# A change to a kernel

A Trainium2 kernel in Tile. Each change is traced through the code before it is run; then its result is given, and at the end why.

## The reference

~~~python
import math
import jax, jax.numpy as jnp
from jax import lax
import numpy as np
D_MODEL = 1024
BATCH = 1
SEQ = 1024
DEPTH = 1
D_BRANCH = D_MODEL
N_BRANCH = 3
CONV_K = 31
HGRN_HEAD = 128
HGRN_HEADS = D_BRANCH // HGRN_HEAD
HGRN_CHUNK = 64
FOX_HEAD = 64
FOX_HEADS = D_BRANCH // FOX_HEAD
Q_BLOCK = 128
EPS = 1e-6
SPLIT_SIZES = (D_BRANCH, D_BRANCH, D_BRANCH,
               D_BRANCH, D_BRANCH, D_BRANCH, D_BRANCH,
               D_BRANCH, D_BRANCH, D_BRANCH, D_BRANCH, FOX_HEADS,
               N_BRANCH * D_MODEL)
N_IN = sum(SPLIT_SIZES)
kernel_name = 'hybrid_conv_hgrn2_fox_gated'
def rms_norm(x, g):
    xf = x.astype(jnp.float32)
    y = xf * lax.rsqrt(jnp.mean(xf * xf, axis=-1, keepdims=True) + EPS)
    return (y * g.astype(jnp.float32)).astype(x.dtype)
def layer_norm(x, g, b):
    xf = x.astype(jnp.float32)
    mu = jnp.mean(xf, axis=-1, keepdims=True)
    var = jnp.mean(jnp.square(xf - mu), axis=-1, keepdims=True)
    y = (xf - mu) * lax.rsqrt(var + EPS)
    return (y * g.astype(jnp.float32) + b.astype(jnp.float32)).astype(x.dtype)
def conformer_conv(val, glu_gate, conv_w, conv_b, ln_g, ln_b):
    u = val * jax.nn.sigmoid(glu_gate)
    y = lax.conv_general_dilated(
        u, conv_w[:, None, :].astype(u.dtype), window_strides=(1,),
        padding=[(CONV_K - 1, 0)],
        dimension_numbers=('NWC', 'WIO', 'NWC'),
        feature_group_count=D_BRANCH) + conv_b
    return jax.nn.silu(layer_norm(y, ln_g, ln_b))
def hgrn2(q, f_pre, i, lb, norm_g):
    B, S, _ = q.shape
    H, Dh, C = HGRN_HEADS, HGRN_HEAD, HGRN_CHUNK
    nc = S // C
    f32 = jnp.float32
    qf = jax.nn.silu(q.astype(f32))
    z = f_pre.astype(f32)
    lbf = lb.astype(f32)
    f = lbf + (1.0 - lbf) * jax.nn.sigmoid(z)
    k = 1.0 - f
    log_f = jnp.logaddexp(jnp.log(lbf), jnp.log1p(-lbf) + jax.nn.log_sigmoid(z))
    v = i.astype(f32)
    def to_chunks(t):
        return t.reshape(B, nc, C, H, Dh).transpose(1, 0, 3, 2, 4)
    causal = jnp.tril(jnp.ones((C, C), dtype=bool))
    def step(state, xs):
        qc, kc, vc, gc = xs
        b = jnp.cumsum(gc, axis=2)
        diff = b[:, :, :, None, :] - b[:, :, None, :, :]
        decay = jnp.exp(jnp.where(causal[:, :, None], diff, -jnp.inf))
        scores = jnp.einsum('bhtd,bhsd,bhtsd->bhts', qc, kc, decay)
        o = (jnp.einsum('bhts,bhsv->bhtv', scores, vc)
             + jnp.einsum('bhtd,bhdv->bhtv', qc * jnp.exp(b), state))
        b_last = b[:, :, -1:, :]
        new_state = (jnp.exp(b_last[:, :, 0, :])[..., None] * state
                     + jnp.einsum('bhsd,bhsv->bhdv', kc * jnp.exp(b_last - b), vc))
        return new_state, o
    s0 = jnp.zeros((B, H, Dh, Dh), f32)
    _, o = lax.scan(step, s0, (to_chunks(qf), to_chunks(k), to_chunks(v), to_chunks(log_f)))
    o = o.transpose(1, 0, 3, 2, 4).reshape(B, S, H, Dh)
    o = o * lax.rsqrt(jnp.mean(o * o, axis=-1, keepdims=True) + EPS)
    o = o * norm_g.astype(f32).reshape(H, Dh)
    return o.reshape(B, S, D_BRANCH).astype(q.dtype)
def forgetting_attention(q, k, v, f_logit, qn_g, kn_g):
    B, S, _ = q.shape
    H, Dh = FOX_HEADS, FOX_HEAD
    f32 = jnp.float32
    qh = rms_norm(q.reshape(B, S, H, Dh), qn_g).transpose(0, 2, 1, 3)
    kh = rms_norm(k.reshape(B, S, H, Dh), kn_g).transpose(0, 2, 1, 3)
    vh = v.reshape(B, S, H, Dh).transpose(0, 2, 1, 3)
    F = jnp.cumsum(jax.nn.log_sigmoid(f_logit.astype(f32)), axis=1).transpose(0, 2, 1)
    nb = S // Q_BLOCK
    q_blocks = qh.reshape(B, H, nb, Q_BLOCK, Dh).transpose(2, 0, 1, 3, 4)
    F_blocks = F.reshape(B, H, nb, Q_BLOCK).transpose(2, 0, 1, 3)
    key_pos = jnp.arange(S)
    scale = 1.0 / math.sqrt(Dh)
    def block(args):
        qb, Fb, blk = args
        logits = jnp.einsum('bhqd,bhkd->bhqk', qb, kh).astype(f32) * scale
        logits = logits + Fb[..., None] - F[:, :, None, :]
        q_pos = blk * Q_BLOCK + jnp.arange(Q_BLOCK)
        logits = jnp.where(key_pos[None, :] <= q_pos[:, None], logits, -jnp.inf)
        p = jax.nn.softmax(logits, axis=-1).astype(vh.dtype)
        return jnp.einsum('bhqk,bhkd->bhqd', p, vh)
    out = lax.map(block, (q_blocks, F_blocks, jnp.arange(nb)))
    return out.transpose(1, 0, 3, 2, 4).reshape(B, S, D_BRANCH)
def setup_inputs(seed: int = 0) -> dict:
    key = jax.random.key(seed)
    ks = jax.random.split(key, 15)
    nrm = jax.random.normal
    return {
        'x': nrm(ks[0], (BATCH, SEQ, D_MODEL), jnp.float32),
        'norm_g': 1.0 + 0.02 * nrm(ks[1], (DEPTH, D_MODEL), jnp.float32),
        'w_in': nrm(ks[2], (DEPTH, D_MODEL, N_IN), jnp.float32) * D_MODEL ** -0.5,
        'conv_w': nrm(ks[3], (DEPTH, CONV_K, D_BRANCH), jnp.float32) * CONV_K ** -0.5,
        'conv_b': 0.02 * nrm(ks[4], (DEPTH, D_BRANCH), jnp.float32),
        'conv_ln_g': 1.0 + 0.02 * nrm(ks[5], (DEPTH, D_BRANCH), jnp.float32),
        'conv_ln_b': 0.02 * nrm(ks[6], (DEPTH, D_BRANCH), jnp.float32),
        'hgrn_lb_logits': 0.5 * nrm(ks[7], (DEPTH, D_BRANCH), jnp.float32),
        'hgrn_norm_g': 1.0 + 0.02 * nrm(ks[8], (DEPTH, D_BRANCH), jnp.float32),
        'fox_f_bias': 2.0 + 0.1 * nrm(ks[9], (DEPTH, FOX_HEADS), jnp.float32),
        'fox_qn_g': 1.0 + 0.02 * nrm(ks[10], (DEPTH, FOX_HEAD), jnp.float32),
        'fox_kn_g': 1.0 + 0.02 * nrm(ks[11], (DEPTH, FOX_HEAD), jnp.float32),
        'w_branch': nrm(ks[12], (DEPTH, N_BRANCH, D_BRANCH, D_MODEL), jnp.float32) * D_BRANCH ** -0.5,
        'w_out': nrm(ks[13], (DEPTH, D_MODEL, D_MODEL), jnp.float32) * (0.5 * D_MODEL ** -0.5),
    }
def reference(x, norm_g, w_in, conv_w, conv_b, conv_ln_g, conv_ln_b, hgrn_lb_logits,
              hgrn_norm_g, fox_f_bias, fox_qn_g, fox_kn_g, w_branch, w_out):
    B, S, _ = x.shape
    split_points = np.cumsum(SPLIT_SIZES)[:-1].tolist()
    p = jax.nn.softmax(hgrn_lb_logits.astype(jnp.float32), axis=0)
    cum = jnp.cumsum(p, axis=0)
    lower_bounds = cum - cum[0:1]
    for l in range(DEPTH):
        h = rms_norm(x, norm_g[l])
        proj = jnp.einsum('bsd,dn->bsn', h, w_in[l])
        (a_val, a_glu, a_gate, b_q, b_f, b_i, b_gate,
         c_q, c_k, c_v, c_gate, c_f, merge) = jnp.split(proj, split_points, axis=-1)
        ya = conformer_conv(a_val, a_glu, conv_w[l], conv_b[l], conv_ln_g[l], conv_ln_b[l]) * jax.nn.silu(a_gate)
        yb = hgrn2(b_q, b_f, b_i, lower_bounds[l], hgrn_norm_g[l]) * jax.nn.silu(b_gate)
        yc = forgetting_attention(c_q, c_k, c_v, c_f + fox_f_bias[l], fox_qn_g[l], fox_kn_g[l]) * jax.nn.silu(c_gate)
        branches = jnp.stack([ya, yb, yc], axis=2)
        branch_d = jnp.einsum('bskc,kcd->bskd', branches, w_branch[l])
        gates = jax.nn.sigmoid(merge.reshape(B, S, N_BRANCH, D_MODEL))
        mixed = jnp.sum(gates * branch_d, axis=2)
        x = x + jnp.einsum('bsd,de->bse', mixed, w_out[l])
    return x
_drawn_inputs = setup_inputs
def setup_inputs(seed=0):
    import zlib
    import numpy as np
    out = dict(_drawn_inputs(seed))
    spreads = {}
    factors = {'norm_g': 8.0,
     'conv_b': 32.439,
     'conv_ln_g': 48.739,
     'conv_ln_b': 48.325,
     'hgrn_norm_g': 37.629,
     'fox_f_bias': 8.0,
     'fox_qn_g': 8.0,
     'fox_kn_g': 8.0}
    for name, (base, spread) in spreads.items():
        noise = np.random.default_rng([zlib.crc32(name.encode()), seed]).standard_normal(out[name].shape)
        drawn = base * np.exp(spread * noise) if base else spread * noise
        out[name] = __import__('jax').numpy.asarray(drawn.astype(out[name].dtype))
    for name, factor in factors.items():
        out[name] = (out[name] * factor).astype(out[name].dtype)
    return out
~~~

## The kernel

This version passes the check below. Parts that the changes do not touch are left out, as marked.

~~~python
from contextlib import ExitStack
import concourse.bass as bass
import concourse.bass_isa as bass_isa
import concourse.tile as tile
from concourse import mybir
from concourse.masks import make_identity
F32 = mybir.dt.float32
F32R = mybir.dt.float32r
BF16 = mybir.dt.bfloat16
UI32 = mybir.dt.uint32
AF = mybir.ActivationFunctionType
ALU = mybir.AluOpType
PSUM = bass.MemoryType.PSUM
DRAM = bass.MemoryType.DRAM
RMAX = bass_isa.ReduceOp.max
P = 128
S = 1024
H2 = 512
KT = 8
EPS = 1e-6
NEG = -1e30
FW = 1056
NF1, NF2 = 10, 7
RES = 5
HP = 300
NLB = 3
NWARM = 16
class Free:
    def __init__(self):
        self.late, self.early, self.is_early = [], [], set()
    def add(self, pool, n, name, early):
        for i in range(n):
            t = pool.tile([P, FW], F32, name=f"{name}{i}")
            if early:
                self.early.append(t)
                self.is_early.add(id(t))
            else:
                self.late.append(t)
    def n(self, late=False):
        return len(self.late) + (0 if late else len(self.early))
    def get(self, late=False):
        return self.early.pop(0) if self.early and not late else self.late.pop(0)
    def put(self, *ts):
        for t in ts:
            (self.early if id(t) in self.is_early else self.late).append(t)
class Co:
    def __init__(self, gen, name):
        self.gen, self.name = gen, name
        self.last = 0.0
        self.ready = 0.0
        self.cond = None
        self.dve = False
class Sched:
    MARGIN = 1500.0
    def __init__(self, nc):
        self.nc = nc
        self.t = {"pe": 0.0, "act": 0.0, "dve": 0.0, "pool": 0.0}
        self.cos = []
        self.cur = None
        self.lin = None
        self.table = "-"
    def use(self, e, ns):
        c = self.cur
        s = max(self.t[e], c.last)
        self.t[e] = c.last = s + ns
    def mm(self, out, lhsT, rhs, start, stop, ns):
        if self.cur is self.lin:
            self.t["pe"] += ns
            self.cur.last = self.t["pe"]
        else:
            self.use("pe", ns)
        self.nc.tensor.matmul(out, lhsT=lhsT, rhs=rhs, start=start, stop=stop)
    def tr(self, out, in_, ident):
        self.use("pe", 110)
        self.nc.tensor.transpose(out, in_, ident)
    def act(self, out, in_, func, **kw):
        ns = 0.833 * in_.free_size() + 100 + 93 * (len(kw) > 0)
        want = {AF.Exp: "e", AF.Ln: "l", AF.Sigmoid: "s", AF.Tanh: "es"}.get(func)
        if want is not None and self.table not in want:
            self.table = want[0]
            ns += 1283
        self.use("act", ns)
        return self.nc.scalar.activation(out, in_, func, **kw)
    def tt(self, out, a, b, op):
        self.use("dve", 1.04 * out.free_size() + 65)
        self.nc.vector.tensor_tensor(out=out, in0=a, in1=b, op=op)
    def stt(self, out, a, s, b, op0, op1):
        self.use("dve", 1.04 * out.free_size() + 65)
        self.nc.vector.scalar_tensor_tensor(out=out, in0=a, scalar=s, in1=b, op0=op0, op1=op1)
    def ts(self, out, a, s1, s2, op0, op1):
        self.use("dve", 0.6 * out.free_size() + 65)
        self.nc.vector.tensor_scalar(out=out, in0=a, scalar1=s1, scalar2=s2, op0=op0, op1=op1)
    def cp(self, out, in_):
        self.use("dve", 0.6 * out.free_size() + 65)
        self.nc.vector.tensor_copy(out, in_)
    def pred(self, out, mask, data):
        self.use("dve", 1.04 * out.free_size() + 90)
        self.nc.vector.copy_predicated(out, mask, data)
    def start(self, gen, name, dve=False):
        c = Co(gen, name)
        c.dve = dve
        c.last = c.ready = self.cur.last if self.cur is not None else 0.0
        self.cos.append(c)
        return c
    def resume(self, c):
        self.cur = c
        if c is not self.lin:
            c.last = max(c.last, 0.0)
        try:
# ... lines 110 to 118 left out
        return True
    def run(self, lin):
        self.lin = Co(lin, "lin")
        linlive = True
        while linlive or self.cos:
            pe = self.t["pe"]
            pick = None
            for c in self.cos:
                if c.cond is not None and not c.cond():
                    continue
                if c.dve:
                    if self.t["dve"] > pe + 1500 or c.ready > pe + 2000:
                        continue
                elif c.ready > pe:
                    continue
                pick = c
                break
            if pick is not None:
                if not self.resume(pick):
                    self.cos.remove(pick)
                continue
            if linlive and (self.lin.cond is None or self.lin.cond()):
                linlive = self.resume(self.lin)
                continue
            rest = [c.ready if not c.dve else max(c.ready - 2000, self.t["dve"] - 1500)
                    for c in self.cos if c.cond is None or c.cond()]
            if not rest:
                raise RuntimeError("stuck: " + ", ".join(c.name for c in self.cos))
            self.t["pe"] = max(pe + 50, min(rest))
def build(tc, x, norm_g, w_in, conv_w, conv_b, ln_g, ln_b, hgrn_g, f_bias, qn_g, kn_g,
          w_branch, w_out, out, dbg=None):
    nc = tc.nc
    sc = Sched(nc)
# ... lines 152 to 157 left out
    const = ctx.enter_context(tc.tile_pool(name="const", bufs=1))
    wpool = ctx.enter_context(tc.tile_pool(name="wpool", bufs=2))
    f1pool = ctx.enter_context(tc.tile_pool(name="f1", bufs=1))
    psum = ctx.enter_context(tc.tile_pool(name="psum", bufs=2, space=PSUM))
    dram = ctx.enter_context(tc.tile_pool(name="dram", bufs=1, space=DRAM))
    hctx = ExitStack()
    hpool = hctx.enter_context(tc.tile_pool(name="hpool", bufs=1, side="right"))
    p1ctx = ExitStack()
    banks = [psum.tile([P, H2], F32, name=f"bank{i}", bufs=1) for i in range(8)]
    lbanks, xbanks = banks[:NLB], banks[NLB:]
    def ps_lin():
        lbanks.append(lbanks.pop(0))
        return lbanks[-1]
    def bget(n):
        if len(xbanks) < n:
            yield lambda: len(xbanks) >= n
        return [xbanks.pop(0) for _ in range(n)]
    def bput(*ts):
        xbanks.extend(ts)
    ident = const.tile([P, P], F32, name="ident")
    make_identity(nc, ident)
    identb = const.tile([P, P], BF16, name="identb")
    nc.vector.tensor_copy(identb, ident)
    eps_t = const.tile([P, 1], F32, name="eps_t")
    nc.vector.memset(eps_t, EPS)
    warm = const.tile([P, 1], F32, name="warm")
    nc.scalar.activation(warm, eps_t, AF.Sqrt)
    eps4_t = const.tile([P, 1], F32, name="eps4_t")
    nc.vector.memset(eps4_t, 4 * EPS)
    one_t = const.tile([P, 1], F32, name="one_t")
    nc.vector.memset(one_t, 1.0)
    ones_bd = const.tile([P, P], F32, name="ones_bd")
# ... lines 190 to 192 left out
    ones_g = const.tile([P, P], F32, name="ones_g")
    nc.vector.memset(ones_g, 1.0 / 128)
    ones_l = const.tile([P, P], F32, name="ones_l")
    nc.vector.memset(ones_l, 1.0 / 1024)
    ones64 = const.tile([P, 64], F32, name="ones64")
    nc.vector.memset(ones64, 1.0)
    ind2 = const.tile([P, 2], F32, name="ind2")
# ... lines 200 to 202 left out
    cmask = const.tile([P, P], BF16, name="cmask")
    lvl = {m: const.tile([P, 192], F32, name=f"lvl{m}") for m in (2, 8)}
    lvl1 = const.tile([P, 64], F32, name="lvl1")
    vecs = const.tile([P, KT, 35], F32, name="vecs")
    taps = const.tile([P, KT, 31], F32, name="taps")
    lnh = const.tile([P, KT, 2], F32, name="lnh")
    ghalf = const.tile([P, KT, 1], F32, name="ghalf")
    gq = const.tile([P, 1], F32, name="gq")
    gk = const.tile([P, 1], F32, name="gk")
    fb = const.tile([16, 1], F32, name="fb")
    negF = const.tile([P, KT, 16], F32, name="negF")
    rk = const.tile([P, 2, KT, 2], F32, name="rk")
    sm = const.tile([P, 168], F32, name="sm")
    ss = const.tile([P, KT, 4], F32, name="ss")
    dgs = [const.tile([P, P], F32, name=f"dg{i}") for i in range(2)]
    with tc.tile_pool(name="mk", bufs=1) as mk:
        t = mk.tile([P, P], F32, name="mk_t")
        nc.gpsimd.memset(t, 0.0)
        nc.gpsimd.affine_select(out=t, in_=t, pattern=[[1, P]], compare_op=ALU.is_ge, fill=NEG,
                                base=0, channel_multiplier=-1)
        nc.vector.tensor_copy(cmask, t)
        for m in (2, 8):
            g = P // (4 * m)
            nc.gpsimd.memset(lvl[m], 1.0)
            lv = lvl[m].rearrange("p (g c) -> p g c", g=g)
            off = 0
            for j in range(3):
                w = (3 - j) * m
                v = lv[:, :, off:off + w]
                nc.gpsimd.affine_select(out=v, in_=v, pattern=[[-4 * m, g], [0, w]],
                                        compare_op=ALU.is_ge, fill=0.0, base=-j * m,
                                        channel_multiplier=1)
                nc.gpsimd.affine_select(out=v, in_=v, pattern=[[4 * m, g], [0, w]],
                                        compare_op=ALU.is_ge, fill=0.0, base=(j + 1) * m - 1,
                                        channel_multiplier=-1)
                off += w
        nc.gpsimd.memset(lvl1, 1.0)
        nc.gpsimd.affine_select(out=lvl1, in_=lvl1, pattern=[[-2, 64]], compare_op=ALU.is_equal,
                                fill=0.0, base=0, channel_multiplier=1)
    F = Free()
    F.add(f1pool, NF1, "fa", False)
    f2pool = p1ctx.enter_context(tc.tile_pool(name="f2", bufs=1))
    F.add(f2pool, NF2, "fb", True)
    Qst = [f2pool.tile([P, S], F32R, name=f"qst{h}") for h in range(2)]
    Khi = [f2pool.tile([P, S], F32R, name=f"khi{h}") for h in range(2)]
    Klo = [f2pool.tile([P, S], F32R, name=f"klo{h}") for h in range(2)]
    Gt = [f2pool.tile([P, KT, 192], F32, name=f"gt{h}") for h in range(2)]
    nc.vector.memset(Klo[0][64:128].bitcast(F32), 0.0)
    nc.vector.memset(Klo[1][0:64].bitcast(F32), 0.0)
    ydram = {b: dram.tile([KT, P, S], F32, name=f"y{b}") for b in "bc"}
    zdram = dram.tile([KT, P, S], F32, name="zdram")
    mdram = dram.tile([KT, P, S], F32, name="mdram")
    stage = {"f2_out": False}
    def need(n, late=False):
        return lambda: F.n(late) >= n
    def fput(*ts):
        F.put(*ts)
    class Job:
        def __init__(self, src, X, done, pre=None):
            self.src, self.X, self.done, self.pre = src, X, done, pre
            self.raw = self.hi = self.lo = None
    def fetch(j):
        j.raw = wpool.tile([P, KT, P], F32, name="wraw", tag="wraw", bufs=3)
        nc.sync.dma_start(out=j.raw, in_=j.src.rearrange("(k p) c -> p k c", p=P))
    def split(j, eng=nc.vector, pin=lambda ins: ins):
        j.hi = wpool.tile([P, KT, P], F32R, name="whi", tag="whi", bufs=2)
        j.lo = wpool.tile([P, KT, P], F32R, name="wlo", tag="wlo", bufs=2)
        with tc.high_priority(0 if sc.lin is None else HP):
            pin(nc.scalar.activation(j.hi, j.raw, AF.Copy))
            pin(eng.tensor_tensor(out=j.lo, in0=j.raw, in1=j.hi.bitcast(F32), op=ALU.subtract))
        sc.t["act"] += 950
        sc.t["dve"] += 1130
    def lin(jobs):
        seq = [(0, 0), (1, 0), (0, 1), (1, 1)] + [(n, h) for n in range(2, len(jobs)) for h in (0, 1)]
        for m, (n, half) in enumerate(seq):
            j = jobs[n]
            for i in {0: (2,), 3: (3,)}.get(m, (n + 2,) if n > 1 and not half else ()):
                if i < len(jobs):
                    fetch(jobs[i])
            for i in {0: (), 3: (2,)}.get(m, (n + 1,) if n > 1 and not half else ()):
                if i < len(jobs):
                    split(jobs[i])
            if not half and j.pre is not None:
                yield from j.pre()
            X = j.X()
            ps = ps_lin()
            hs = slice(half * H2, (half + 1) * H2)
            for k in range(KT):
                a, b = X[0][k][:, hs], X[1][k][:, hs]
                sc.mm(ps, j.hi[:, k, :], a, k == 0, False, 216)
                sc.mm(ps, j.hi[:, k, :], b, False, False, 216)
                sc.mm(ps, j.lo[:, k, :], a, False, k == KT - 1, 216)
                if k == 3:
                    yield 0
            j.done(half, hs, ps)
            yield 0
    hX = lambda: [[h[:, k, :] for k in range(KT)] for h in hT]
    def new_pair(c):
        return {"c": c}
    busy = {"K": False, "Q": False, "G": False}
    NEWTON = (-0.0625, 0.1875)
    def fgate_done(half, hs, ps):
        st = fg
        if half == 0:
            st["z"] = F.get()
        z = st["z"]
        sc.act(z[0:16, hs], ps[0:16, :], AF.Identity, bias=fb)
        if half == 1:
            a, b = F.get(), F.get()
            sc.act(a[0:16, 0:S], z[0:16, 0:S], AF.Abs)
            sc.act(a[0:16, 0:S], a[0:16, 0:S], AF.Exp, scale=-1.0)
            sc.act(a[0:16, 0:S], a[0:16, 0:S], AF.Ln, bias=one_t[0:16])
            sc.stt(z[0:16, 0:S], z[0:16, 0:S], 0.0, a[0:16, 0:S], ALU.min, ALU.subtract)
            nc.vector.memset(a[0:16, 0:S], 1.0)
            sc.use("dve", 2800)
            nc.vector.tensor_tensor_scan(out=b[0:16, 0:S], data0=a[0:16, 0:S], data1=z[0:16, 0:S],
                                         initial=0.0, op0=ALU.mult, op1=ALU.add)
            st["F"] = b
            fput(z, a)
            sc.start(fgate2(), "fgate2")
    fg = {}
    def fgate2():
        yield
        b = fg["F"]
        pt, = yield from bget(1)
        for k in range(KT):
            sc.tr(pt[:, k * 16:(k + 1) * 16], b[0:16, k * P:(k + 1) * P], ident[0:16, 0:16])
        sc.act(negF, pt[:, 0:128].rearrange("p (k h) -> p k h", k=KT), AF.Copy, scale=-1.0)
        fput(b)
        bput(pt)
    def q_pre(st):
        def f():
            yield need(2 + RES)
            st["qg"], st["sq"] = F.get(), F.get()
        return f
    def q_done(st):
        def f(half, hs, ps):
            sc.act(st["qg"][:, hs], ps, AF.Identity, scale=gq)
            sc.act(st["sq"][:, hs], ps, AF.Square)
        return f
    def k_pre(st):
        def f():
            yield lambda: F.n() >= 2 + RES and not busy["K"]
            busy["K"] = True
            st["sk"], st["y0"] = F.get(), F.get()
        return f
    def k_done(st):
        def f(half, hs, ps):
            for h in range(2):
                a = slice(h * 64, h * 64 + 64)
                b = slice(64 - h * 64, 128 - h * 64)
                sc.act(Khi[h][a, hs], ps[a, :], AF.Copy, scale=gk[a])
                sc.act(Khi[h][b, hs], ps[a, :], AF.Copy, scale=gk[a])
                sc.stt(Klo[h][a, hs], ps[a, :], gk[a], Khi[h][a, hs].bitcast(F32),
                       ALU.mult, ALU.subtract)
            sc.act(st["sk"][:, hs], ps, AF.Square)
            if half == 1:
                sc.start(qkprep(st), f"qk{st['c']}")
        return f
    def qkprep(st):
        sk, sq, qg, y0 = st["sk"], st["sq"], st["qg"], st["y0"]
        r = st["rk"] = rk[:, st["c"] % 2]
        yield
# ... lines 366 to 372 left out
        for half in range(2):
            hs = slice(half * H2, (half + 1) * H2)
            sc.mm(pq[half], ones_bd, sq[:, hs], True, True, 860)
        sc.act(u, pv, AF.Ln, bias=eps_t)
        for half in range(2):
            hs = slice(half * H2, (half + 1) * H2)
            sc.act(y0[:, hs], pq[half], AF.Ln, bias=eps_t)
        sc.act(r, u, AF.Exp, scale=-0.5)
# ... lines 381 to 385 left out
        sc.tt(r, r, v, ALU.mult)
        sc.act(sq[:, sl], y0[:, sl], AF.Square)
        for half in range(2):
            hs = slice(half * H2, (half + 1) * H2)
            sc.stt(sq[:, hs], pq[half], EPS, sq[:, hs], ALU.add, ALU.mult)
        fput(sk)
        bput(pk, p0, p1)
        sc.ts(sq[:, sl], sq[:, sl], NEWTON[0], NEWTON[1], ALU.mult, ALU.add)
        sc.tt(y0[:, sl], y0[:, sl], sq[:, sl], ALU.mult)
        sc.tt(qg[:, sl], qg[:, sl], y0[:, sl], ALU.mult)
        fput(sq, y0)
        yield lambda: not busy["Q"]
        busy["Q"] = True
        for h in range(2):
# ... lines 400 to 402 left out
            sc.tt(Qst[h][b, :], qg[a, sl], Qst[h][a, :].bitcast(F32), ALU.subtract)
        fput(qg)
        st["q"] = st["k"] = True
    def v_pre(st):
        def f():
            yield need(2 + RES)
            st["vT"], st["V"] = F.get(), F.get()
        return f
    def v_done(st, tag, cb):
        def f(half, hs, ps):
            sc.act(st["vT"][:, hs], ps, AF.Copy)
            if half == 1:
                sc.start(vprep(st, tag, cb), f"v{tag}{st['c']}")
        return f
    def vprep(st, tag, cb):
        vT, V = st["vT"], st["V"]
        yield
        for half in range(2):
# ... lines 421 to 426 left out
            yield
        fput(vT)
        st["v"] = True
        if cb is not None:
            cb()
    def g_pre(st):
        def f():
            yield need(2 + RES)
            st["gt"], st["th"] = F.get(), F.get()
        return f
    def g_done(st):
        def f(half, hs, ps):
            sc.act(st["th"][:, hs], ps, AF.Tanh, scale=0.5)
            sc.stt(st["gt"][:, hs], st["th"][:, hs], 1.0, ps, ALU.add, ALU.mult)
            if half == 1:
                fput(st.pop("th"))
                st["g"] = True
        return f
    def att(st):
        c = st["c"]
        yield lambda: st.get("q") and st.get("k") and st.get("v") and F.n() >= 2
        st["L"], st["O"] = F.get(), F.get()
        st["left"] = 4
        for i in (3, 2, 1, 0):
            yield need(i + 2)
            T = [F.get() for _ in range(i + 1)]
            MB = F.get()
            blks = []
            for j in range(2 * i + 2):
                if j < 2 * i:
                    v = T[j // 2][:, 0:S].rearrange("p (h b t) -> p h b t", h=2, b=2)[:, :, j % 2, :]
                else:
                    d = T[i][:, 0:768].rearrange("p (h t) -> p h t", h=2)
                    v = d[:, :, 0:256] if j == 2 * i else d[:, :, 256:384]
                blks.append(v)
            for j in range(2 * i + 2):
# ... lines 463 to 483 left out
    def soft(st, i, T, MB, blks):
        c = st["c"]
        M = MB[:, 0:H2].rearrange("p (h t) -> p h t", h=2)
        B = MB[:, H2:S].rearrange("p (h t) -> p h t", h=2)
        V = st["V"]
        def fold(op):
            if i:
                sc.tt(M, blks[0], blks[1], op)
            else:
                sc.cp(M, blks[0])
            for j in range(2 if i else 1, 2 * i + 2):
                v = M if j < 2 * i + 1 else M[:, :, P:256]
                sc.tt(v, v, blks[j], op)
        fold(ALU.max)
        sc.use("pool", 3600)
        nc.gpsimd.partition_all_reduce(MB[:, H2:S], MB[:, 0:H2], P, RMAX)
        yield 0
        for k in range(i):
# ... lines 502 to 510 left out
        if not st.get("g"):
            yield lambda: st.get("g")
        po, pl = yield from bget(2)
        for j in range(2 * i + 2):
# ... lines 515 to 521 left out
        sc.act(st["L"][:, ts_], pl[:, 0:256], AF.Copy)
        fput(*T)
        sc.stt(st["O"][:, ts_], po[:, 0:256], 0.5, st["gt"][:, ts_], ALU.mult, ALU.mult)
        fput(MB)
        bput(po, pl)
        st["left"] -= 1
        if st["left"] == 0:
            L, O = st["L"][:, 0:S], st["O"][:, 0:S]
# ... lines 530 to 532 left out
            nc.sync.dma_start(out=ydram["c"][c], in_=O)
            fput(V, st["gt"], st["L"], st["O"])
            prog["c"] += 1
    def bq_pre(st):
        def f():
            yield lambda: F.n() >= 1 + RES and not busy["G"]
            busy["G"] = True
            st["sg"] = F.get()
        return f
    def bq_done(st):
        def f(half, hs, ps):
            sg = st["sg"][:, hs]
            sc.act(sg, ps, AF.Tanh, scale=0.5)
            sc.stt(Gt[0][:, half * 4:half * 4 + 4, 0:P], sg.rearrange("p (c t) -> p c t", c=4), 1.0,
                   ps.rearrange("p (c t) -> p c t", c=4), ALU.add, ALU.mult)
            if half == 1:
                fput(st.pop("sg"))
        return f
    def bf_pre(st):
        def f():
            yield need(2 + RES)
            st["f"], st["k0"] = F.get(), F.get()
        return f
    def bf_done(st):
        def f(half, hs, ps):
            sc.act(st["f"][:, hs], ps, AF.Sigmoid)
            sc.act(st["k0"][:, hs], ps, AF.Sigmoid, scale=-1.0)
        return f
    def hgrn(st):
# ... lines 562 to 570 left out
        Sv = Ss[:, 0:S].rearrange("p (c t) -> p c t", c=KT)
        sc.nc.gpsimd.memset(Ss[:, 0:S], 0.0)
        sc.tt(G0[:, :, P:P + 64], q0[:, :, :, 1], f4[:, :, :, 1], ALU.mult)
        qa2 = qa[:, 0:S].rearrange("p (c g e) -> p c g e", c=KT, e=2)
# ... lines 575 to 598 left out
        for li, (m, Tm, Um, Tn) in enumerate(((2, T2, U2, T8), (8, T8, U8, T32),
                                              (32, T32, U32, T128))):
            n = S // m
            G = n // 4
# ... lines 603 to 608 left out
            Uv = Um.rearrange("p (g s) -> p g s", s=3)
            bc = lambda a, w: a.unsqueeze(3).broadcast_to([P, G, w, m])
            sc.act(gv[:, :, 0:4:3, :], qv[:, :, 1:3, :], AF.Copy)
            sc.act(gv[:, :, 5, :], qv[:, :, 3, :], AF.Copy)
# ... lines 613 to 619 left out
            sc.act(qn[:, :, 0, :], qv[:, :, 0, :], AF.Copy)
            sc.tt(qn[:, :, 1:4, :], gv[:, :, 0:3, :], bc(Tv[:, :, 0:1], 3) if False else
                  Tv[:, :, 0:1].unsqueeze(3).broadcast_to([P, G, 3, m]), ALU.mult)
            yield mark
            kn_ready = False
            for cp in range(4):
# ... lines 626 to 632 left out
                for j in range(3):
                    w = (3 - j) * m
                    if m < 32:
# ... lines 636 to 638 left out
                        sc.pred(dst[:, :, :, (j + 1) * m:4 * m],
                                mk_[:, :, off:off + w].unsqueeze(1).broadcast_to([P, 2, gpc, w]),
                                src[:, :, :, off:off + w])
                    else:
                        a = slice(32 * j, 32 * j + 32)
                        sc.act(Sv[a, cs, (j + 1) * m:P], pv[a, :, off:off + w], AF.Copy)
# ... lines 645 to 665 left out
        for hf in range(2):
# ... lines 667 to 672 left out
            for q in range(4):
# ... lines 674 to 678 left out
                if ch == 0:
                    sc.act(St[:, ns], kvp, AF.Copy)
                else:
                    sc.stt(St[:, ns], St[:, ch * P:(ch + 1) * P], T128[:, ch:ch + 1], kvp,
                           ALU.mult, ALU.add)
            bput(ps)
            yield sc.t["pe"] + 600
        fput(k_in)
        yield
        yield lambda: st.get("g")
        pst = []
        for hf in range(2):
# ... lines 691 to 712 left out
        nc.sync.dma_start(out=ydram["b"][c], in_=tmp[:, 0:S])
        fput(Ss, T, KN, St, tmp, V, q_in, st["gt"])
        prog["b"] += 1
    prog = {"c": 0, "b": 0, "conv": 0, "z": 0}
    cv = {}
    def glu_pre(st):
        def f():
            yield need(2, True)
            st["th"], st["u"] = F.get(True), F.get(True)
            nc.gpsimd.memset(st["u"][:, 0:30], 0.0)
        return f
    def glu_done(st):
        def f(half, hs, ps):
            sc.act(st["th"][:, hs], ps, AF.Tanh, scale=0.5)
        return f
    def val_done(st):
        def f(half, hs, ps):
            sc.stt(st["u"][:, 30 + half * H2:30 + (half + 1) * H2], st["th"][:, hs], 1.0, ps,
                   ALU.add, ALU.mult)
            if half == 1:
                fput(st.pop("th"))
                sc.start(conv(st), f"conv{st['c']}", dve=True)
        return f
    def conv(st):
        c, u = st["c"], st["u"]
        yield lambda: prog["conv"] == c and F.n(True) >= (2 if c == 0 else 1)
        z = F.get(True)
        zz = z[:, 0:S]
        sc.ts(zz, u[:, 0:S], taps[:, c, 0:1], vecs[:, c, 31:32], ALU.mult, ALU.add)
        for i in range(1, 31):
            yield
            sc.stt(zz, u[:, i:i + S], taps[:, c, i:i + 1], zz, ALU.mult, ALU.add)
        fput(u)
        if c == 0:
            cv["sum"] = F.get(True)
            sc.cp(cv["sum"][:, 0:S], zz)
        else:
            sc.tt(cv["sum"][:, 0:S], cv["sum"][:, 0:S], zz, ALU.add)
        nc.sync.dma_start(out=zdram[c], in_=zz)
        fput(z)
        prog["conv"] += 1
        if c == KT - 1:
            sc.start(lnstats(), "lnstats")
    def lnstats():
# ... lines 757 to 765 left out
        for c in range(KT):
# ... lines 767 to 770 left out
            if c == 0:
                sc.act(ssq[:, 0:S], z, AF.Square)
            else:
                sc.act(z, z, AF.Square)
                sc.tt(ssq[:, 0:S], ssq[:, 0:S], z, ALU.add)
            yield sc.t["dve"]
        fput(*zt)
        rs = cv["rs"] = mean
        for half in range(2):
# ... lines 780 to 789 left out
            bput(ps)
        fput(ssq)
        cv["done"] = True
    Y = {}
    def yload(b):
        yield lambda: "pool" in Y and Y["free"]
        Y["free"] = False
        for k in range(KT):
            yield need(1)
            t = F.get()
            nc.sync.dma_start(out=t[:, 0:S], in_=ydram[b][k])
            sc.act(Y["hi"][k], t[:, 0:S], AF.Copy)
            sc.tt(Y["lo"][k], t[:, 0:S], Y["hi"][k].bitcast(F32), ALU.subtract)
            fput(t)
            yield 0
        Y[b] = True
    mg = {}
    def merge_pre(b, j):
        def f():
            yield need(1, True)
            mg[b, j] = F.get(True)
        return f
    def merge_done(b, j):
        def f(half, hs, ps):
            sc.act(mg[b, j][:, hs], ps, AF.Tanh, scale=0.5)
        return f
    def br_pre(b, j):
        def f():
# ... lines 818 to 821 left out
            if b == "a":
                yield lambda: cv.get("ya") == KT
                if "mix" not in Y:
                    hctx.close()
                    mp = ctx.enter_context(tc.tile_pool(name="mix", bufs=1, side="right"))
                    Y["mix"] = [[mp.tile([P, S], F32R, name=f"mx{n}{k}") for k in range(KT)]
                                for n in ("hi", "lo")]
            else:
                yield lambda: Y.get(b)
        return f
    def br_done(b, j):
        def f(half, hs, ps):
# ... lines 834 to 837 left out
            if b == "a":
                mh, ml = Y["mix"][0][j][:, hs], Y["mix"][1][j][:, hs]
                sc.act(mh, th, AF.Copy, scale=0.5)
                sc.stt(ml, th, 0.5, mh.bitcast(F32), ALU.mult, ALU.subtract)
            else:
                nc.sync.dma_start(out=mdram[j, :, hs], in_=th)
            if half == 1:
                if b != "c":
                    fput(mg[b, j, "old"])
                fput(mg[b, j])
                if j == KT - 1:
                    Y["free"] = True
        return f
    def yX():
        return [Y["hi"], Y["lo"]]
    def ag_pre(st):
        def f():
            yield lambda: cv.get("done") and Y["free"] and F.n() >= 4
            st["gt"], st["th"], st["z"], st["w"] = (F.get() for _ in range(4))
            nc.sync.dma_start(out=st["z"][:, 0:S], in_=zdram[st["c"]])
        return f
    def ag_done(st):
        def f(half, hs, ps):
# ... lines 861 to 864 left out
            if half == 1:
# ... lines 866 to 873 left out
                sc.tt(Y["lo"][c], w, Y["hi"][c].bitcast(F32), ALU.subtract)
                fput(*(st[n] for n in ("gt", "th", "z", "w")))
                cv["ya"] = c + 1
                if c == KT - 1:
                    fput(cv["rs"])
        return f
    def o_pre(st):
        def f():
            yield need(3)
            st["t"], st["x"], st["o"] = F.get(), F.get(), F.get()
            c = st["c"]
            nc.sync.dma_start(out=st["x"][:, 0:S].rearrange("p (i e) -> p i e", i=KT),
                              in_=x[:, c * P:(c + 1) * P].rearrange("(i p) e -> p i e", p=P))
        return f
    def o_done(st):
        def f(half, hs, ps):
            sc.act(st["t"][:, hs], ps, AF.Copy)
            sc.start(ofin(st, half, hs), f"o{st['c']}")
        return f
    def ofin(st, half, hs):
# ... lines 894 to 904 left out
        if half == 1:
            fput(st["t"], st["x"], st["o"])
    def col(o, c, w=P):
        return w_in[:, o * S + c * P:o * S + c * P + w]
    jobs = []
    jobs.append(Job(w_in[:, 11 * S:11 * S + P], hX, fgate_done, lambda: iter([need(3)])))
    t128 = [const.tile([P, KT], F32, name=f"t128_{i}") for i in range(2)]
    for c in range(KT):
        sa, sb = new_pair(c), new_pair(c)
        sb["T128"] = t128[c % 2]
        jobs.append(Job(col(7, c), hX, q_done(sa), q_pre(sa)))
        jobs.append(Job(col(8, c), hX, k_done(sa), k_pre(sa)))
        jobs.append(Job(col(9, c), hX, v_done(sa, "c", (lambda s: lambda: sc.start(att(s), f"att{s['c']}"))(sa)), v_pre(sa)))
        jobs.append(Job(col(10, c), hX, g_done(sa), g_pre(sa)))
        jobs.append(Job(col(3, c), hX, bq_done(sb), bq_pre(sb)))
        jobs.append(Job(col(4, c), hX, bf_done(sb), bf_pre(sb)))
        jobs.append(Job(col(5, c), hX, v_done(sb, "b", (lambda s: lambda: sc.start(hgrn(s), f"hg{s['c']}"))(sb)), v_pre(sb)))
        jobs.append(Job(col(6, c), hX, g_done(sb), g_pre(sb)))
    def swap():
        yield lambda: prog["c"] == KT and prog["b"] == KT and len(F.early) == NF2
        F.early = []
        p1ctx.close()
        yp = ctx.enter_context(tc.tile_pool(name="yp", bufs=1))
        Y["hi"] = [yp.tile([P, S], F32R, name=f"yhi{k}") for k in range(KT)]
        Y["lo"] = [yp.tile([P, S], F32R, name=f"ylo{k}") for k in range(KT)]
        Y["pool"], Y["free"] = True, True
        sc.start(yload("c"), "yloadc")
    def conv_jobs(c):
        s = {"c": c}
        return [Job(col(1, c), hX, glu_done(s), glu_pre(s)), Job(col(0, c), hX, val_done(s))]
    def mcol(b, j):
        o = 11 * S + 16 + "abc".index(b) * S + j * P
        return w_in[:, o:o + P]
    def mjob(b, j):
        return Job(mcol(b, j), hX, merge_done(b, j), merge_pre(b, j))
    def bjob(b, j):
        i = "abc".index(b)
        return Job(w_branch[i][:, j * P:(j + 1) * P], yX, br_done(b, j), br_pre(b, j))
    jobs += conv_jobs(0) + conv_jobs(1)
    jobs += [mjob("c", 0), mjob("c", 1)]
    for j in range(KT):
        jobs.append(bjob("c", j))
        if j + 2 < KT:
            jobs += conv_jobs(j + 2)
            jobs.append(mjob("c", j + 2))
    jobs += [mjob("b", 0), mjob("b", 1)]
    for j in range(KT):
        jobs.append(bjob("b", j))
        if j + 2 < KT:
            jobs.append(mjob("b", j + 2))
    for c in range(KT):
        s = {"c": c}
        jobs.append(Job(col(2, c), hX, ag_done(s), ag_pre(s)))
    jobs += [mjob("a", j) for j in range(KT)]
    jobs += [bjob("a", j) for j in range(KT)]
    for c in range(KT):
        s = {"c": c}
        jobs.append(Job(w_out[:, c * P:(c + 1) * P], lambda: Y["mix"], o_done(s), o_pre(s)))
    hT = [hpool.tile([P, KT, S], F32R, name=n) for n in ("hT_hi", "hT_lo")]
    xts = [F.get(True) for _ in range(KT)]
    gbc, vst = F.get(True), F.get(True)
    sq = F.get()
    for i in range(KT):
        nc.sync.dma_start(out=xts[i][:, 0:S], in_=x[i * P:(i + 1) * P, :])
        if i == 0:
            nc.sync.dma_start(out=gbc[:, 0:S], in_=norm_g.broadcast_to([P, S]))
        if i in (3, 5):
            fetch(jobs[(i - 3) // 2])
    keep = tc.keep_in_program_order
    sbanks = banks[:7]
    for _ in range(NWARM):
        nc.tensor.matmul(banks[7][:, 0:P], lhsT=ident, rhs=ident, start=True, stop=True)
    pts = {}
    def col3(i):
        return [ss[:, i, n:n + 1] for n in range(3)]
    def x_sq(i, pin):
        pin(nc.scalar.activation(sq[:, 0:S], xts[i][:, 0:S], AF.Square, accum_out=ss[:, i, 0:1]))
    def x_sqrt(i, pin):
        v, r, _ = col3(i)
        pin(nc.vector.tensor_scalar(out=v, in0=v, scalar1=1.0 / S, scalar2=EPS, op0=ALU.mult,
                                    op1=ALU.add))
        pin(nc.scalar.activation(r, v, AF.Sqrt))
    def x_g(i, pin):
        e = nc.gpsimd if i % 2 else nc.vector
        pin(e.tensor_tensor(out=xts[i][:, 0:S], in0=xts[i][:, 0:S], in1=gbc[:, 0:S], op=ALU.mult))
    def x_dg(i, pin):
        v, r, e = col3(i)
        pin(nc.vector.reciprocal(r, r))
        pin(nc.vector.scalar_tensor_tensor(out=e, in0=r, scalar=v, in1=r, op0=ALU.mult,
                                           op1=ALU.mult))
        pin(nc.vector.tensor_scalar(out=e, in0=e, scalar1=-0.5, scalar2=1.5, op0=ALU.mult,
                                    op1=ALU.add))
        pin(nc.vector.tensor_scalar(out=dgs[i % 2], in0=ident, scalar1=r, scalar2=e,
                                    op0=ALU.mult, op1=ALU.mult))
    def x_mm(i, pin):
        for hb in range(2):
            sbanks.append(sbanks.pop(0))
            pt = pts[i, hb] = sbanks[-1]
            for q in range(4):
                kk = hb * 4 + q
                pin(nc.tensor.matmul(pt[:, q * P:(q + 1) * P], lhsT=xts[i][:, kk * P:(kk + 1) * P],
                                     rhs=dgs[i % 2], start=True, stop=True))
    def x_out(i, hb, pin):
        dst = [h[:, hb * 4:hb * 4 + 4, i * P:(i + 1) * P] for h in hT]
        pv = pts[i, hb].rearrange("p (a b) -> p a b", a=4)
        pin(nc.scalar.activation(dst[0], pv, AF.Copy))
        pin(nc.vector.tensor_tensor(out=dst[1], in0=pv, in1=dst[0].bitcast(F32), op=ALU.subtract))
    x_sq(0, keep), x_sqrt(0, keep), x_g(0, keep), x_dg(0, keep), x_mm(0, keep)
    x_sq(1, keep), x_sqrt(1, keep), x_g(1, keep), x_dg(1, keep), x_mm(1, keep), x_sq(2, keep)
    x_sqrt(2, keep), x_g(2, keep), x_out(0, 0, keep), x_dg(2, keep), x_mm(2, keep)
    x_sq(3, keep), x_sqrt(3, keep), x_g(3, keep), x_out(0, 1, keep), x_dg(3, keep)
    x_out(1, 0, keep), x_out(1, 1, keep), x_mm(3, keep)
    x_out(2, 0, keep), split(jobs[0], nc.gpsimd, keep), x_out(2, 1, keep)
    x_out(3, 0, keep), x_out(3, 1, keep)
    free = lambda ins: ins
    for i in range(4, KT):
        x_sq(i, keep), x_sqrt(i, keep), x_g(i, free), x_dg(i, free), x_mm(i, free)
        x_out(i, 0, keep), x_out(i, 1, keep)
        if i == 5:
            split(jobs[1], nc.gpsimd)
    nc.sync.dma_start(out=vst[0:31, 0:S], in_=conv_w[0])
    for r, a in ((31, conv_b), (32, ln_g), (33, ln_b), (34, hgrn_g)):
        nc.sync.dma_start(out=vst[r:r + 1, 0:S], in_=a)
    for h in range(2):
        for dst, a in ((gq, qn_g), (gk, kn_g)):
            nc.sync.dma_start(out=dst[h * 64:(h + 1) * 64, :], in_=a[0].unsqueeze(1))
    nc.sync.dma_start(out=fb, in_=f_bias[0].unsqueeze(1))
    pt = xbanks[0]
    for k in range(KT):
        nc.tensor.transpose(pt[:, k * 35:(k + 1) * 35], vst[0:35, k * P:(k + 1) * P],
                            ident[0:35, 0:35])
    nc.vector.tensor_copy(vecs, pt[:, 0:KT * 35].rearrange("p (k r) -> p k r", k=KT))
    nc.vector.tensor_scalar(out=taps, in0=vecs[:, :, 0:31], scalar1=0.5, scalar2=None,
                            op0=ALU.mult)
    nc.vector.tensor_scalar(out=lnh, in0=vecs[:, :, 32:34], scalar1=0.5, scalar2=None,
                            op0=ALU.mult)
    nc.vector.tensor_scalar(out=ghalf, in0=vecs[:, :, 34:35], scalar1=0.5, scalar2=None,
                            op0=ALU.mult)
    fput(gbc, vst, sq, *xts)
    sc.start(swap(), "swap")
    def yb():
        yield lambda: Y.get("c") and Y["free"]
        sc.start(yload("b"), "yloadb")
    sc.start(yb(), "yb")
    sc.run(lin(jobs))
    ctx.close()
    return sc
_INS = ["x", "norm_g", "w_in", "conv_w", "conv_b", "conv_ln_g", "conv_ln_b", "hgrn_norm_g",
        "fox_f_bias", "fox_qn_g", "fox_kn_g", "w_branch", "w_out"]
_OUTS = [((1, 1024, 1024), "float32")]
def kernel(**inputs):
    import numpy as _np
    import concourse.bacc as _bacc
    import concourse.tile as _tile
    from concourse import mybir as _mybir
    from concourse.bass_utils import run_bass_kernel_spmd as _run
    nc = _bacc.Bacc("TRN2", target_bir_lowering=False, num_devices=1)
    arrays, args = {}, []
    for name in _INS:
        a = _np.ascontiguousarray(inputs[name])
        arrays[f"in_{name}_dram"] = a
        args.append(nc.dram_tensor(f"in_{name}_dram", a.shape, _mybir.dt.from_np(a.dtype), kind="ExternalInput").ap())
    for i, (shape, dtype) in enumerate(_OUTS):
        dt = _mybir.dt.from_np(_np.dtype(dtype))
        args.append(nc.dram_tensor(f"out_{i}_dram", shape, dt, kind="ExternalOutput").ap())
    with _tile.TileContext(nc, schedule_with_timeline_sim=True) as tc:
        build(tc, *args)
    r = _run(nc, [arrays], core_ids=[0])
    got = tuple(r.results[0][f"out_{i}_dram"] for i in range(len(_OUTS)))
    return got[0]
~~~

## The check

Each version is built for the chip and then run in the instruction-level simulator with its race detector on. The run must end, and the outputs must be finite and agree with the reference within bounds. A version can fail by a data race, a semaphore race, a deadlock, NaN or inf, wrong values, a read of memory that it has not written, or a refusal by the build. The simulator fills memory that was never written with NaN and refuses most reads of bytes that still belong to an earlier tile. Tile gives a tile its slot at its first write; tiles of one tag take their slots in the order in which the code first writes them, while other ready work may be reordered; a deadlock over slots is found when the kernel is built.

## Change 1, to the kernel above

~~~diff
--- before.py
+++ after.py
@@ -272,7 +272,7 @@
             pin(eng.tensor_tensor(out=j.lo, in0=j.raw, in1=j.hi.bitcast(F32), op=ALU.subtract))
         sc.t["act"] += 950
         sc.t["dve"] += 1130
-    def lin(jobs):
+    def lin(jobs, hooks):
         seq = [(0, 0), (1, 0), (0, 1), (1, 1)] + [(n, h) for n in range(2, len(jobs)) for h in (0, 1)]
         for m, (n, half) in enumerate(seq):
             j = jobs[n]
@@ -294,6 +294,8 @@
                 sc.mm(ps, j.lo[:, k, :], a, False, k == KT - 1, 216)
                 if k == 3:
                     yield 0
+            if m in hooks:
+                hooks[m]()
             j.done(half, hs, ps)
             yield 0
     hX = lambda: [[h[:, k, :] for k in range(KT)] for h in hT]
@@ -964,6 +966,8 @@
     xts = [F.get(True) for _ in range(KT)]
     gbc, vst = F.get(True), F.get(True)
     sq = F.get()
+    xgs = [F.get() for _ in range(4)]
+    xg = xgs + xts[4:]
     for i in range(KT):
         nc.sync.dma_start(out=xts[i][:, 0:S], in_=x[i * P:(i + 1) * P, :])
         if i == 0:
@@ -986,7 +990,7 @@
         pin(nc.scalar.activation(r, v, AF.Sqrt))
     def x_g(i, pin):
         e = nc.gpsimd if i % 2 else nc.vector
-        pin(e.tensor_tensor(out=xts[i][:, 0:S], in0=xts[i][:, 0:S], in1=gbc[:, 0:S], op=ALU.mult))
+        pin(e.tensor_tensor(out=xg[i][:, 0:S], in0=xts[i][:, 0:S], in1=gbc[:, 0:S], op=ALU.mult))
     def x_dg(i, pin):
         v, r, e = col3(i)
         pin(nc.vector.reciprocal(r, r))
@@ -1002,26 +1006,38 @@
             pt = pts[i, hb] = sbanks[-1]
             for q in range(4):
                 kk = hb * 4 + q
-                pin(nc.tensor.matmul(pt[:, q * P:(q + 1) * P], lhsT=xts[i][:, kk * P:(kk + 1) * P],
+                pin(nc.tensor.matmul(pt[:, q * P:(q + 1) * P], lhsT=xg[i][:, kk * P:(kk + 1) * P],
                                      rhs=dgs[i % 2], start=True, stop=True))
     def x_out(i, hb, pin):
         dst = [h[:, hb * 4:hb * 4 + 4, i * P:(i + 1) * P] for h in hT]
         pv = pts[i, hb].rearrange("p (a b) -> p a b", a=4)
         pin(nc.scalar.activation(dst[0], pv, AF.Copy))
         pin(nc.vector.tensor_tensor(out=dst[1], in0=pv, in1=dst[0].bitcast(F32), op=ALU.subtract))
-    x_sq(0, keep), x_sqrt(0, keep), x_g(0, keep), x_dg(0, keep), x_mm(0, keep)
-    x_sq(1, keep), x_sqrt(1, keep), x_g(1, keep), x_dg(1, keep), x_mm(1, keep), x_sq(2, keep)
-    x_sqrt(2, keep), x_g(2, keep), x_out(0, 0, keep), x_dg(2, keep), x_mm(2, keep)
-    x_sq(3, keep), x_sqrt(3, keep), x_g(3, keep), x_out(0, 1, keep), x_dg(3, keep)
-    x_out(1, 0, keep), x_out(1, 1, keep), x_mm(3, keep)
-    x_out(2, 0, keep), split(jobs[0], nc.gpsimd, keep), x_out(2, 1, keep)
-    x_out(3, 0, keep), x_out(3, 1, keep)
-    free = lambda ins: ins
-    for i in range(4, KT):
-        x_sq(i, keep), x_sqrt(i, keep), x_g(i, free), x_dg(i, free), x_mm(i, free)
-        x_out(i, 0, keep), x_out(i, 1, keep)
-        if i == 5:
+    K = keep
+    x_sq(0, K), x_sqrt(0, K), x_g(0, K), x_dg(0, K), x_mm(0, K)
+    x_sq(1, K), x_sqrt(1, K), x_g(1, K), x_dg(1, K), x_mm(1, K)
+    x_sq(2, K), x_sqrt(2, K), x_g(2, K), x_dg(2, K), x_mm(2, K)
+    x_sq(3, K), x_sqrt(3, K), x_g(3, K), x_out(0, 0, K), x_dg(3, K), x_mm(3, K)
+    x_out(0, 1, K), split(jobs[0], nc.gpsimd, K)
+    for i in (1, 2, 3):
+        x_out(i, 0, K), x_out(i, 1, K)
+    def free(ins):
+        return ins
+    def x_two(i):
+        for n in (i, i + 1):
+            x_sq(n, free), x_sqrt(n, free), x_g(n, free), x_dg(n, free)
+        if i == 4:
             split(jobs[1], nc.gpsimd)
+    def x_two_out(i):
+        for n in (i, i + 1):
+            x_mm(n, free)
+            for hb in range(2):
+                x_out(n, hb, free)
+        if i == 4:
+            x_two(6)
+        else:
+            fput(gbc, sq, *xts[4:])
+    x_two(4)
     nc.sync.dma_start(out=vst[0:31, 0:S], in_=conv_w[0])
     for r, a in ((31, conv_b), (32, ln_g), (33, ln_b), (34, hgrn_g)):
         nc.sync.dma_start(out=vst[r:r + 1, 0:S], in_=a)
@@ -1040,13 +1056,13 @@
                             op0=ALU.mult)
     nc.vector.tensor_scalar(out=ghalf, in0=vecs[:, :, 34:35], scalar1=0.5, scalar2=None,
                             op0=ALU.mult)
-    fput(gbc, vst, sq, *xts)
+    fput(vst, *xgs, *xts[0:4])
     sc.start(swap(), "swap")
     def yb():
         yield lambda: Y.get("c") and Y["free"]
         sc.start(yload("b"), "yloadb")
     sc.start(yb(), "yb")
-    sc.run(lin(jobs))
+    sc.run(lin(jobs, {0: lambda: x_two_out(4), 1: lambda: x_two_out(6)}))
     ctx.close()
     return sc
 _INS = ["x", "norm_g", "w_in", "conv_w", "conv_b", "conv_ln_g", "conv_ln_b", "hgrn_norm_g",
~~~

### Trace

Step 1. The diff in order.
- `lin(jobs, hooks)` gains a dictionary. After the 24 matmuls of trip `m`, and before `j.done(half, hs, ps)`, `hooks[m]()` runs.
- `xgs = [F.get() for _ in range(4)]` takes four more [P, 1056] F32 tiles; `xg = xgs + xts[4:]`.
- `x_g` writes `xg[i]`, and `x_mm` reads `xg[i]` as lhsT.
- The prologue is reordered. Row tiles 0 to 3 are finished pinned, `x_two(4)` does the front half of tiles 4 and 5, and `x_two_out` holds the rest. It touches `dgs`, `ss`, `sq`, the `sbanks` rotation and `hT`.
- The final `fput` returns `vst, *xgs, *xts[0:4]`; `gbc, sq, *xts[4:]` go back inside the second hook.
- `sc.run(lin(jobs, {0: ..., 1: ...}))` passes hooks for m = 0 and m = 1.

Step 2. Does the free list hold four more tiles? There are 10 late tiles and 7 early ones. `xts` takes 8 late, `gbc, vst` take 2 late, `sq` takes 1 early. `xgs` then takes 4 early, leaving 2. No pop from an empty list, and no new SBUF is allocated.

After the last `fput`, 17 − 6 = 11 tiles are free. Job 0 needs 3 and `fgate_done` takes `z`, leaving 10. `q_pre` of job 1 needs 2 + RES = 7. That is met, so no wait sticks here.

Step 3. Are the `xg` bytes written before they are read? For i = 0..3, `x_g(i)` writes `xg[i][:, 0:S]` and `x_mm(i)` reads columns 0 to 1023 of the same tile, later in the code. For i = 4..7, `xg[i]` is `xts[i]`, multiplied in place after `x_sq(i)` has read it. Both engines used (GpSimd for odd i, VectorE for even i) write SBUF, which is legal.

Step 4. Do `dgs` survive the split into two halves? `x_two(4)` writes `dgs[0]` (i = 4) and `dgs[1]` (i = 5). Hook 0 issues `x_mm(4)` and `x_mm(5)`, and only then calls `x_two(6)`, which rewrites both. The order in the code gives Tile a read before each rewrite. `ss[:, i, :]` is separate for each i.

Step 5. Is every column of `hT` written before a job reads it? `seq` starts (0,0), (1,0), (0,1), (1,1). Trips m = 0 and m = 1 read columns 0:512, from tiles 0 to 3, all emitted in the prologue. Trip m = 2 reads 512:1024, which is tiles 4 to 7. Hook 0 writes tiles 4 and 5, hook 1 writes 6 and 7, both before m = 2. The `hT` side is complete.

Step 6. Which banks do the held-back `x_mm` calls use? `sbanks = banks[:7]`, and each half does `sbanks.append(sbanks.pop(0))` and takes `sbanks[-1]`. The n-th use is therefore bank n mod 7:
- i = 0: banks 0, 1
- i = 1: banks 2, 3
- i = 2: banks 4, 5
- i = 3: banks 6, 0
- i = 4: banks 1, 2
- i = 5: banks 3, 4
- i = 6: banks 5, 6
- i = 7: uses 14 and 15, so banks 0, 1

Pinned part: `x_mm(3)` reuses bank 0, and `x_out(0, 0, K)` stands before it. Bank 1 is reused by `x_mm(4)`, after `x_out(1, ...)` and `x_out(0, 1, K)`. These close.

Step 7. Which banks does `lin` hold meanwhile? `lbanks` is `banks[:3]`, rotated in the same way by `ps_lin()`. So m = 0 gets bank 0, m = 1 bank 1, m = 2 bank 2. The only coroutines started before then are `swap` and `yb`. `swap` waits for `prog["c"] == KT`, `yb` waits for `Y.get("c")`, and no printed line of either calls `ps_lin`.

Does a hook touch the bank whose `done` is still pending? Trip m = 0: bank 0 holds the finished sums of job 0 half 0. Hook 0 writes banks 1, 2, 3, 4. Then `fgate_done` reads bank 0 by `sc.act(z[0:16, hs], ps[0:16, :], ...)`. Bank 0 is intact. Bank 3, used by the `vecs` transposes through `xbanks[0]`, was read by `tensor_copy(vecs, ...)` earlier in the code.

Step 8. Trip m = 1: `q_pre` yields and is satisfied, then `ps = ps_lin()` is bank 1. Twenty-four matmuls put job 1 half 0, that is q of pair 0 for positions 0 to 511, into bank 1. Then `hooks[1]()` runs `x_two_out(6)`:
- `x_mm(6)` fills banks 5 and 6, and `x_out(6, ...)` reads them.
- `x_mm(7)` takes bank 0 for hb = 0. Its old content was already read by `fgate_done` at m = 0.
- `x_mm(7)` takes bank 1 for hb = 1. Four matmuls with `start=True` write columns 0:128, 128:256, 256:384 and 384:512, which covers all 512.

The Trainium skill's PSUM page says that a matmul with the first flag overwrites the elements it writes. The q sums in bank 1 are gone before any instruction has read them.

Step 9. Only then does `j.done(half, hs, ps)` run with `ps` still bank 1. `q_done` issues `sc.act(st["qg"][:, hs], ps, AF.Identity, scale=gq)` and the Square into `st["sq"]`. Both follow the code order after `x_mm(7)`, so Tile's dependencies make them wait for the overwriting matmuls. They read the transposed, normalised row tile 7 instead of q. No race arises: the accesses to one tile object are ordered, merely in the wrong sense. The bytes are written and belong to the same `bank1` tile, so no memory refusal arises either.

Could scheduling rescue it? The read of bank 1 comes after the write in the code, and `free` only allows reordering of work that does not depend on each other. The fault holds on every schedule.

Step 10. How far does it spread? `qg` and `sq` of pair c = 0 for positions 0 to 511 are built from rows of h for sequence positions 896 to 1023. They are finite, of ordinary size, and the Ln with `bias=eps_t` stays defined. `qkprep` (partly left out) normalises them into `Qst`, and attention heads 0 and 1 get unrelated queries for half the sequence. With `fox_qn_g` and `fox_kn_g` scaled by 8, the softmax is sharp, so other keys win. The 128 affected channels of `yc` go through `w_branch` into every output column of those rows. The hi/lo split products aim at near-fp32 accuracy, so such a change is no rounding matter.

Step 11. Remaining places. `fput(gbc, sq, *xts[4:])` happens after the last reads in the code. `split(jobs[1], nc.gpsimd)` in `x_two(4)` precedes m = 1, and `fetch` of jobs 0 and 1 sits in the load loop. The pinned order follows the dependencies on each engine, so it shows no cycle.

Step 12. Weighing. Buffers, `dgs`, `hT` columns and free counts hold. The one fault met is bank 1 being overwritten by `x_mm(7)` between the matmuls of m = 1 and its `q_done`, certain on every schedule, ordered, and finite. The forecast is a run that ends with wrong values.

Verdict before the run: it gives wrong values (chance of passing: 4 in 100).

### Result

The version gave wrong values.

~~~text
output 0 (1, 1024, 1024): relative error 5.286e-02 (under 2e-2 is asked for); farthest at (0, 365, 322): 36.88590621948242 for -9.468378067016602
~~~

## Trying a fix

Step 8 found it: in `hooks[1]`, `x_mm(7)` overwrites bank 1 before `q_done` reads it. The message's row 365 lies in the spoiled positions 0 to 511; 36.886 for -9.468 and error 5.286e-02 over 2e-2 fit wrong queries. The held-back tiles need banks outside `lbanks`.

~~~diff
--- before.py
+++ after.py
@@ -1038,4 +1038,5 @@
         else:
             fput(gbc, sq, *xts[4:])
+    sbanks = banks[NLB:]
     x_two(4)
     nc.sync.dma_start(out=vst[0:31, 0:S], in_=conv_w[0])
~~~

From row tile 4 on the rotation has banks 3 to 7: tiles 4 and 5 take 3, 4, 5, 6, tiles 6 and 7 take 7, 3, 4, 5. Trips 0 and 1 hold banks 0 and 1, so no pending sum is touched. Reuse follows `x_out` in the code, and bank 3 follows the `vecs` copy. The first `bget` comes only after both hooks. No space is added; the remaining risk is a fault hidden behind this one. Chance of passing: 93 in 100.

The patched version passed the check.

The run confirms that banks 3 to 7 for the last four row tiles remove the overwrite and that no second fault reaches the check; the patched version was not run on a chip. The patch cures the fault and keeps both hooks. It gives up two banks of the rotation: `x_mm(6)` and `x_mm(7)` reuse banks 3, 4 and 5, so they wait for the `x_out` reads of tiles 4 and 5. No other printed place needs the same mend.

## Why change 1 failed

The deciding rule is that contents of a tile that are still needed must be read before the next writer that overwrites them; Tile keeps the order in which the code puts the two. The Trainium skill's PSUM page adds that a first-flag matmul overwrites. In the kernel before the change every `x_mm` and `x_out` was issued before `lin` began, so the two rotations could share `banks[:3]`. A chip would be expected to read the overwritten bank too, since the order itself is wrong (not run).

The trace in hindsight. The forecast was right, by the right cause. Steps 6 to 9 decided it, and their bank numbers hold when recounted. The free counts of step 2 (2 early tiles left, 11 after the last `fput`, 10 after `z`, 7 needed) hold too. Step 10 leans on partly left-out `qkprep`, `soft` and `br_done` for the size of the error; the first run settles that it exceeds the bound. Step 11's claim of no cycle is settled by that run reaching its end. No second fault was named, and the patched version showed none.

To carry over. When work is moved between the matmuls that fill a PSUM tile and the call that reads it, list by hand which bank each rotation hands out at that trip and check that the moved work takes none still waiting to be read.
